# A change to a kernel

A Trainium2 kernel in Tile. Each change is traced through the code before it is run; then its result is given, and at the end why.

## The inputs

From the reference program:

~~~python
D_MODEL = 1024
BATCH = 1
SEQ = 512
DEPTH = 1
DEC_BATCH = 1
DEC_SEQ = 1024
PAST_LEN = 128
D_MIX = D_MODEL
D_ATTN = D_MIX // 2
D_POOL = D_MIX - D_ATTN
HEAD_DIM = 64
N_HEADS = D_ATTN // HEAD_DIM
N_KV_HEADS = 2
GROUP = N_HEADS // N_KV_HEADS
D_Q = N_HEADS * HEAD_DIM
D_KV = N_KV_HEADS * HEAD_DIM
POOL_WINDOWS = (2, 4, 8, 16)
N_POOL_GROUPS = len(POOL_WINDOWS)
POOL_GROUP_DIM = D_POOL // N_POOL_GROUPS
D_IN = D_Q + 2 * D_KV + D_POOL
D_FF = 4 * D_MODEL
GRID_W = 64
ROPE_THETA = 10000.0
Q_BLOCK = 128
EPS = 1e-6
N_MOD = 6
kernel_name = "hymba_attn_pool_encoder"
_first_inputs = setup_inputs
_drawn_inputs = setup_inputs
def setup_inputs(seed: int = 0) -> dict:
    key = jax.random.key(seed)
    ks = jax.random.split(key, 20)
    f32 = jnp.float32
    def nrm(k, shape, scale):
        return jax.random.normal(k, shape, f32) * scale
    def gain(k, shape):
        return 1.0 + 0.02 * jax.random.normal(k, shape, f32)
    return {
        "x_prompt": nrm(ks[0], (BATCH, SEQ, D_MODEL), 1.0),
        "x_sample": nrm(ks[1], (DEC_BATCH, DEC_SEQ, D_MODEL), 1.0),
        "c_prompt": nrm(ks[2], (BATCH, D_MODEL), 1.0),
        "c_sample": nrm(ks[3], (DEC_BATCH, D_MODEL), 1.0),
        "w_ada": nrm(ks[4], (DEPTH, D_MODEL, N_MOD * D_MODEL), 0.5 * D_MODEL ** -0.5),
        "b_ada": nrm(ks[5], (DEPTH, N_MOD * D_MODEL), 0.01),
        "g_pre_mix": gain(ks[6], (DEPTH, D_MODEL)),
        "g_post_mix": gain(ks[7], (DEPTH, D_MODEL)),
        "g_pre_mlp": gain(ks[8], (DEPTH, D_MODEL)),
        "g_post_mlp": gain(ks[9], (DEPTH, D_MODEL)),
        "w_in": nrm(ks[10], (DEPTH, D_MODEL, D_IN), D_MODEL ** -0.5),
        "g_q": gain(ks[11], (DEPTH, HEAD_DIM)),
        "g_k": gain(ks[12], (DEPTH, HEAD_DIM)),
        "w_pool": nrm(ks[13], (DEPTH, N_POOL_GROUPS, POOL_GROUP_DIM, POOL_GROUP_DIM), POOL_GROUP_DIM ** -0.5),
        "pool_scale": gain(ks[14], (DEPTH, D_POOL)),
        "w_out": nrm(ks[15], (DEPTH, D_MIX, D_MODEL), D_MIX ** -0.5),
        "w_ff1": nrm(ks[16], (DEPTH, D_MODEL, D_FF), D_MODEL ** -0.5),
        "w_ff2": nrm(ks[17], (DEPTH, D_FF, D_MODEL), D_FF ** -0.5),
    }
def setup_inputs(seed=0):
    import zlib
    import numpy as np
    out = dict(_first_inputs(seed))
    spreads = {}
    factors = {'b_ada': 3.901,
     'g_pre_mix': 8.0,
     'g_post_mix': 23.143,
     'g_pre_mlp': 98.729,
     'g_post_mlp': 105.773,
     'g_q': 118.64,
     'g_k': 121.396,
     'pool_scale': 68.161}
    for name, (base, spread) in spreads.items():
        noise = np.random.default_rng([zlib.crc32(name.encode()), seed]).standard_normal(out[name].shape)
        drawn = base * np.exp(spread * noise) if base else spread * noise
        out[name] = __import__('jax').numpy.asarray(drawn.astype(out[name].dtype))
    for name, factor in factors.items():
        out[name] = (out[name] * factor).astype(out[name].dtype)
    return out
def setup_inputs(seed=0):
    import zlib
    import numpy as np
    out = dict(_drawn_inputs(seed))
    spreads = {}
    factors = {'g_pre_mlp': 2.675, 'g_post_mlp': 2.771, 'g_q': 8.0, 'g_k': 8.0}
    for name, (base, spread) in spreads.items():
        noise = np.random.default_rng([zlib.crc32(name.encode()), seed]).standard_normal(out[name].shape)
        drawn = base * np.exp(spread * noise) if base else spread * noise
        out[name] = __import__('jax').numpy.asarray(drawn.astype(out[name].dtype))
    for name, factor in factors.items():
        out[name] = (out[name] * factor).astype(out[name].dtype)
    return out
~~~

## The kernel

This version passes the check below.

~~~python
from contextlib import ExitStack
import concourse.bass as bass
import concourse.tile as tile
from concourse import mybir
from concourse._compat import with_exitstack
F32 = mybir.dt.float32
F32R = mybir.dt.float32r
I32 = mybir.dt.int32
BF16 = mybir.dt.bfloat16
AF = mybir.ActivationFunctionType
AL = mybir.AluOpType
AX = mybir.AxisListType
PSUM = bass.MemoryType.PSUM
KB = 8
NFB = 32
EPS = 1e-6
PG = ()
MAGIC = float(0x5F3759DF)
V_GPM, V_GQM, V_GPL, V_GQL, V_PS, V_B, V_C = 0, 8, 16, 24, 32, 36, 84
NV = 100
def weave(fg, bgs):
    credit = [0.0] * len(bgs)
    for _ in fg:
        for i, (bg, rate) in enumerate(bgs):
            credit[i] += rate
            while credit[i] >= 1.0:
                credit[i] -= 1.0
                next(bg, None)
def drain(g):
    for _ in g:
        pass
def chain(*gs):
    for g in gs:
        yield from g
@with_exitstack
def hymba_encoder_layer(ctx, tc, xp, xs, ns_, vec, gqk, rope, edge, ident_in, w_ada_c,
                        w_in_k, w_in, w_pool, w_out, w_ff1, w_ff2, yp, ys):
    nc = tc.nc
    T = {0: 512, 1: 1024}
    NH = {0: 1, 1: 2}
    X = {0: xp, 1: xs}
    Y = {0: yp, 1: ys}
    def open_pool(name, bufs=1, **kw):
        g = tc.tile_pool(name=name, bufs=bufs, reuse_waits="tile", **kw)
        p = g.__enter__()
        return p, (lambda: g.__exit__(None, None, None))
    def open_each(prefix, n, **kw):
        ps = [open_pool(f"{prefix}{i}", **kw) for i in range(n)]
        def close():
            for _, c in reversed(ps):
                c()
        return [p for p, _ in ps], close
    const = ctx.enter_context(tc.tile_pool(name="const", bufs=1))
    rpool = ctx.enter_context(tc.tile_pool(name="rpool", bufs=2))
    st_p = ctx.enter_context(tc.tile_pool(name="stats", bufs=2))
    dram = ctx.enter_context(tc.tile_pool(name="dram", bufs=1, space=bass.MemoryType.DRAM))
    ps_mm = ctx.enter_context(tc.tile_pool(name="ps_mm", bufs=2, space=PSUM))
    ps_s = ctx.enter_context(tc.tile_pool(name="ps_s", bufs=1, space=PSUM))
    ps_t = ctx.enter_context(tc.tile_pool(name="ps_t", bufs=2, space=PSUM))
    ps_x = ctx.enter_context(tc.tile_pool(name="ps_x", bufs=1, space=PSUM))
    ps_m = ctx.enter_context(tc.tile_pool(name="ps_m", bufs=1, space=PSUM))
    q_d = {c: dram.tile([4, 64, 2, 2, T[c]], F32, name=f"q_d{c}") for c in (0, 1)}
    a_d = {c: dram.tile([4, 2, 2, 64, T[c]], F32, name=f"a_d{c}") for c in (0, 1)}
    p_d = {c: dram.tile([4, 128, T[c]], F32, name=f"p_d{c}") for c in (0, 1)}
    x1_d = {c: dram.tile([8, 128, T[c]], F32, name=f"x1_d{c}") for c in (0, 1)}
    dma = nc.sync.dma_start
    put = nc.scalar.dma_start
    vt = const.tile([128, NV], F32, name="vt")
    dma(vt, vec)
    ident = const.tile([128, 128], F32, name="ident")
    dma(ident, ident_in)
    ones = const.tile([128, 128], F32, name="ones")
    nc.vector.memset(ones, 1.0)
    mod = const.tile([128, 48, 2], F32, name="mod")
    a_mix = const.tile([128, KB, 2], F32, name="a_mix")
    a_mlp = const.tile([128, KB, 2], F32, name="a_mlp")
    gg_mix = const.tile([128, KB, 2], F32, name="gg_mix")
    gg_mlp = const.tile([128, KB, 2], F32, name="gg_mlp")
    edge_t = const.tile([128, 4, 2, 8], F32, name="edge_t")
    wp = const.tile([128, 4, 128], F32, name="wp")
    def bvec(off, n):
        return vt[:, off:off + n].unsqueeze(2).to_broadcast([128, n, 2])
    sc = const.tile([128, 2, KB], F32, name="sc")
    cvt = vt[:, V_C:V_C + 16].rearrange("p (c k) -> p c k", c=2)
    nc.scalar.activation(out=sc, in_=cvt, func=AF.Exp, scale=-1.0)
    nc.vector.tensor_scalar(sc, sc, 1.0, None, op0=AL.add)
    nc.vector.reciprocal(sc, sc)
    nc.vector.tensor_tensor(sc, sc, cvt, AL.mult)
    def load_raw(src, n=1024):
        r = rpool.tile([128, 1024], F32, tag="raw", name="raw")
        dma(r[:, :n], src)
        return r
    wp_ = [None]
    def load_w(src, n=1024, dst=None):
        r = load_raw(src, n)
        if dst is None:
            fh, fl = (wp_[0].tile([128, 1024], F32R, tag=t, name=t)[:, :n] for t in ("wh", "wl"))
        else:
            fh, fl = dst()
        nc.scalar.activation(out=fh, in_=r[:, :n], func=AF.Copy)
        nc.vector.tensor_tensor(fl, r[:, :n], fh.bitcast(F32), AL.subtract)
        return tuple(f.rearrange("p (k m) -> p k m", m=128) for f in (fh, fl))
    w_seq = []
    w_ready = []
    AHEAD = 2
    def next_w():
        while w_seq and len(w_ready) < AHEAD + 1:
            w_ready.append(load_w(*w_seq.pop(0)))
        return w_ready.pop(0)
    def mm_tile():
        return ps_mm.tile([128, 512], F32, tag="mm", name="mm")
    def block(ps, wh, wl, acts, ks=range(KB)):
        for i, k in enumerate(ks):
            ah, al = acts[k]
            nc.tensor.matmul(ps, lhsT=wh[:, k, :], rhs=ah, start=(i == 0), stop=False)
            nc.tensor.matmul(ps, lhsT=wh[:, k, :], rhs=al, start=False, stop=False)
            nc.tensor.matmul(ps, lhsT=wl[:, k, :], rhs=ah, start=False, stop=(i == len(ks) - 1))
            if i % 2 or i == len(ks) - 1:
                yield
    def rsqrt_small(out, ms, shape, pool, tag):
        t = pool.tile(shape, F32, tag=tag + "t", name="rs_t")
        nc.vector.tensor_scalar(out.bitcast(I32), ms.bitcast(I32), -0.5, MAGIC, op0=AL.mult, op1=AL.add)
        for _ in range(3):
            nc.vector.tensor_tensor(t, out, out, AL.mult)
            nc.vector.scalar_tensor_tensor(t, t, -0.5, ms, op0=AL.mult, op1=AL.mult)
            nc.vector.scalar_tensor_tensor(out, t, 1.5, out, op0=AL.add, op1=AL.mult)
    def norm_bc(ms, n=4):
        rs = st_p.tile([128, n], F32, tag="nv_rs", name="nv_rs")
        rsqrt_small(rs, ms, [128, n], st_p, "nv")
        r = ps_m.tile([128, n * 128], F32, tag="m", name="nv_r")
        for j in range(n):
            nc.tensor.matmul(r[:, j * 128:(j + 1) * 128], lhsT=rs[:, j:j + 1].to_broadcast([128, 128]),
                             rhs=ident, start=True, stop=True)
        rt = st_p.tile([128, n * 128], F32, tag="nv_R", name="nv_R")
        nc.scalar.activation(out=rt, in_=r, func=AF.Copy)
        return rt
    def square_sums(m, sq, first, last):
        n = m.shape[1]
        for j in range(n):
            nc.tensor.matmul(m[:, j, :], lhsT=sq[:, j * 128:(j + 1) * 128], rhs=ones[:, 0:m.shape[2]],
                             start=first and j == 0, stop=last and j == n - 1)
    def sums_tile(n=4):
        return ps_m.tile([128, n, 128], F32, tag="m", name="nv_m")
    def norm_sums(m):
        n = m.shape[1]
        ms = st_p.tile([128, n], F32, tag="nv_ms", name="nv_ms")
        nc.vector.tensor_scalar(ms, m[:, :, 0], 1.0 / 1024.0, EPS, op0=AL.mult, op1=AL.add)
        return norm_bc(ms, n)
    def norm_vec(sqs):
        m = sums_tile(sqs[0].shape[1] // 128)
        for i, sq in enumerate(sqs):
            square_sums(m, sq, i == 0, i == len(sqs) - 1)
        return norm_sums(m)
    def sumsq_add(ss, src, m, eng):
        sq = ss if m == 0 else st_p.tile([128, 512], F32, tag="sq", name="sq")[:, :src.shape[-1]]
        nc.scalar.activation(out=sq, in_=src, func=AF.Square)
        if 0 < m < KB - 1:
            eng.tensor_tensor(ss, ss, sq, AL.add)
        return sq
    def modulate(xt, R, a, sh, hh, hl):
        nc.vector.tensor_tensor(xt, xt, R, AL.mult)
        nc.scalar.activation(out=xt, in_=xt, func=AF.Identity, bias=sh, scale=a)
        nc.scalar.activation(out=hh, in_=xt, func=AF.Copy)
        nc.vector.tensor_tensor(hl, xt, hh.bitcast(F32), AL.subtract)
    def gemv_part(c, jb, r, cb, out):
        nc.vector.tensor_tensor_reduce(out=out, in0=r, in1=cb, op0=AL.mult, op1=AL.add,
                                       scale=1.0, scalar=0.0, accum_out=mod[:, jb, c:c + 1])
    def mod_mix(c, k):
        mc = mod[:, k:k + 9:8, c]
        nc.vector.tensor_tensor(mc, mc, vt[:, V_B + k:V_B + k + 9:8], AL.add)
        nc.vector.scalar_tensor_tensor(a_mix[:, k, c:c + 1], mod[:, 8 + k, c:c + 1], 1.0,
                                       vt[:, V_GPM + k:V_GPM + k + 1], op0=AL.add, op1=AL.mult)
    def gemv_cols(c, cb, lo=16, hi=48, pool=None, on_pool=()):
        for jb in range(lo, hi):
            if pool is None:
                r = load_raw(w_ada_c[jb])
            else:
                r = pool.tile([128, 1024], F32, tag="g", name="g", bufs=1)
                dma(r, w_ada_c[jb])
            if jb % 8 in on_pool:
                nc.gpsimd.tensor_tensor(r, r, cb, AL.mult)
                yield
                with tc.issue_after(last_act[0]):
                    nc.scalar.activation(out=r, in_=r, func=AF.Copy, accum_out=mod[:, jb, c:c + 1])
            else:
                gemv_part(c, jb, r, cb, r)
            if jb % 8 == 7:
                j0 = jb - 7
                mc = mod[:, j0:j0 + 8, c]
                nc.vector.tensor_tensor(mc, mc, vt[:, V_B + j0:V_B + j0 + 8], AL.add)
                if j0 == 16:
                    nc.vector.tensor_tensor(gg_mix[:, :, c], mc, vt[:, V_GQM:V_GQM + 8], AL.mult)
                if j0 == 32:
                    nc.vector.scalar_tensor_tensor(a_mlp[:, :, c], mc, 1.0, vt[:, V_GPL:V_GPL + 8],
                                                   op0=AL.add, op1=AL.mult)
                if j0 == 40:
                    nc.vector.tensor_tensor(gg_mlp[:, :, c], mc, vt[:, V_GQL:V_GQL + 8], AL.mult)
            yield
    def make_cb(c, cb):
        for hf in range(2):
            m = ps_m.tile([128, 512], F32, tag="m", name="cbm")
            for k in range(4):
                kb = hf * 4 + k
                nc.tensor.matmul(m[:, k * 128:(k + 1) * 128],
                                 lhsT=sc[:, c, kb:kb + 1].to_broadcast([128, 128]), rhs=ident,
                                 start=True, stop=True)
            nc.scalar.activation(out=cb[:, hf * 512:(hf + 1) * 512], in_=m, func=AF.Copy)
    attc, attc_close = open_pool("attc", side="right")
    inp, inp_close = open_pool("inp", side="right")
    attp, attp_close = open_pool("attp", side="right")
    pq, pq_close = open_pool("pq", side="right")
    pa, pa_close = open_pool("pa")
    pb, pb_close = open_pool("pb")
    pc, pc_close = open_each("pc", 3)
    pd, pd_close = open_pool("pd")
    ac = {0: attp, 1: attc}
    vst = {c: ac[c].tile([128, T[c] // 128, 2, 2, 64], F32R, name=f"vst{c}") for c in (1, 0)}
    kst = {c: ac[c].tile([128, 2, T[c]], F32, name=f"kst{c}") for c in (1, 0)}
    cb0 = inp.tile([128, 1024], F32, name="cb0")
    tabs = inp.tile([128, 4, 8, 64], F32, name="tabs")
    def tmp(name, tag):
        return inp.tile([128, 512], F32, tag=tag, name=name, bufs=1 if tag == "ub" else 2)
    def setup_rest():
        dma(edge_t, edge)
        dma(wp.rearrange("p g d -> p (g d)"), w_pool)
        gt = tmp("gt", "y")
        dma(gt[:, 0:128], gqk.partition_broadcast(128))
        nc.vector.tensor_scalar(gt[:, 0:64], gt[:, 0:64], 0.125, None, op0=AL.mult)
        cst = tmp("cs", "t2")
        dma(cst, rope)
        cs = cst.rearrange("p (a b d) -> p a b d", a=2, b=8)
        def gb(lo):
            return gt[:, lo:lo + 32].unsqueeze(1).to_broadcast([128, 8, 32])
        for qk in range(2):
            o = 64 * qk
            nc.gpsimd.tensor_tensor(tabs[:, 2 * qk, :, 0:32], cs[:, 0], gb(o), AL.mult)
            nc.gpsimd.tensor_tensor(tabs[:, 2 * qk, :, 32:64], cs[:, 0], gb(o + 32), AL.mult)
            nc.gpsimd.tensor_scalar(tabs[:, 2 * qk + 1, :, 0:32], cs[:, 1], -1.0, None, op0=AL.mult)
            nc.gpsimd.tensor_tensor(tabs[:, 2 * qk + 1, :, 0:32], tabs[:, 2 * qk + 1, :, 0:32], gb(o + 32), AL.mult)
            nc.gpsimd.tensor_tensor(tabs[:, 2 * qk + 1, :, 32:64], cs[:, 1], gb(o), AL.mult)
    R_t = {}
    h_t = {}
    n_post = [0]
    s2 = ps_s.tile([128, 1024], F32, tag="s", name="s2")
    def pre_norm(hf):
        ms = st_p.tile([128, 4], F32, tag="pn_ms", name="pn_ms")
        for j in range(4):
            x = raw_tile()
            dma(x, ns_[hf * 4 + j])
            nc.scalar.activation(out=x, in_=x, func=AF.Square, accum_out=ms[:, j:j + 1])
            yield
        nc.vector.tensor_scalar(ms, ms, 1.0 / 1024.0, EPS, op0=AL.mult, op1=AL.add)
        R_t[1, hf] = norm_bc(ms)
        yield
    def raw_tile():
        return rpool.tile([128, 1024], F32, tag="raw", name="raw")
    def make_h(c, hf, pool):
        R = R_t[c, hf]
        for k in range(KB):
            hh = pool[k].tile([128, 512], F32R, name=f"hh{hf}_{k}")
            hl = pool[k].tile([128, 512], F32R, name=f"hl{hf}_{k}")
            if k % 2 == 0:
                x2 = raw_tile().rearrange("p (k t) -> p k t", k=2)
                dma(x2, X[c][k:k + 2, :, hf * 512:(hf + 1) * 512].rearrange("k p t -> p k t"))
            modulate(x2[:, k % 2], R, a_mix[:, k, c:c + 1], mod[:, k, c:c + 1], hh, hl)
            h_t[c, hf, k] = (hh, hl)
            yield
    last_act = [None]
    def evac(ps, t=None):
        t = st_p.tile([128, 512], F32, tag="ss", name="xT") if t is None else t
        last_act[0] = nc.scalar.activation(out=t, in_=ps, func=AF.Copy).ins
        return t
    def natural(xT, pool=None, tag="t", out=None):
        t = (pool or ps_t).tile([128, 512], F32, tag=tag, name="nat") if out is None else out
        for j in range(4):
            nc.tensor.transpose(t[:, j * 128:(j + 1) * 128], xT[:, j * 128:(j + 1) * 128], ident)
        return t
    def qk_post(c, hf, xT, blk):
        is_q = blk < 4
        n_post[0] += 1
        t = natural(xT, ps_m, "m") if n_post[0] % 2 else natural(xT, out=s2[:, 512:1024])
        yield
        sq = st_p.tile([128, 512], F32, tag="sq", name="sqh")
        nc.scalar.activation(out=sq, in_=t, func=AF.Square)
        ms = st_p.tile([128, 8], F32, tag="qms", name="qms")
        nc.vector.tensor_reduce(ms, sq.rearrange("p (g d) -> p g d", d=64), AX.X, AL.add)
        nc.vector.tensor_scalar(ms, ms, 1.0 / 64.0, EPS, op0=AL.mult, op1=AL.add)
        rs = st_p.tile([128, 8], F32, tag="qrs", name="qrs")
        rsqrt_small(rs, ms, [128, 8], st_p, "q")
        yield
        y = tmp("y", "y")
        nc.vector.tensor_tensor(y.rearrange("p (g d) -> p g d", d=64), t.rearrange("p (g d) -> p g d", d=64),
                                rs.unsqueeze(2).to_broadcast([128, 8, 64]), AL.mult)
        b0 = hf * 4
        tC = tabs[:, 0 if is_q else 2, b0:b0 + 4, :].unsqueeze(2).to_broadcast([128, 4, 2, 64])
        tS = tabs[:, 1 if is_q else 3, b0:b0 + 4, :].unsqueeze(2).to_broadcast([128, 4, 2, 64])
        t2 = tmp("t2", "t2")
        y4, b4 = (z.rearrange("p (j h d) -> p j h d", j=4, h=2) for z in (y, t2))
        nc.vector.tensor_tensor(b4[:, :, :, 0:32], y4[:, :, :, 32:64], tS[:, :, :, 0:32], AL.mult)
        nc.vector.tensor_tensor(b4[:, :, :, 32:64], y4[:, :, :, 0:32], tS[:, :, :, 32:64], AL.mult)
        nc.vector.tensor_tensor(y4, y4, tC, AL.mult)
        nc.vector.tensor_tensor(y, y, t2, AL.add)
        yield
        tt = natural(y)
        hl = inp.tile([128, 2, 512], F32R, tag="rh", name="rh", bufs=2)
        nc.scalar.activation(out=hl[:, 0], in_=tt, func=AF.Copy)
        nc.vector.tensor_tensor(hl[:, 1], tt, hl[:, 0].bitcast(F32), AL.subtract)
        sl = slice(hf * 512, (hf + 1) * 512)
        if is_q:
            for h in range(2):
                put(q_d[c][blk, :, h, :, sl], hl[h * 64:h * 64 + 64].bitcast(F32))
        else:
            for p in range(2):
                for h in range(2):
                    put(kst[c][p * 64:p * 64 + 64, h, sl], hl[h * 64:h * 64 + 64, p].bitcast(F32))
        yield
    def v_post(c, hf, xT):
        t = natural(xT)
        tv = t.rearrange("p (j h d) -> p j h d", j=4, h=2)
        vh = vst[c][:, hf * 4:hf * 4 + 4, :, 0, :]
        vl = vst[c][:, hf * 4:hf * 4 + 4, :, 1, :]
        nc.scalar.activation(out=vh, in_=tv, func=AF.Copy)
        nc.vector.tensor_tensor(vl, tv, vh.bitcast(F32), AL.subtract)
        yield
    u_t = {}
    def u_evac(c, hf, ps, g):
        n = T[c]
        if hf == 0:
            u = pq.tile([128, 8 + 512 + 8], F32, name=f"up{g}") if c == 0 else \
                inp.tile([128, 8 + 1024 + 8], F32, tag="u", name="u", bufs=1)
            nc.gpsimd.memset(u[:, 0:8], 0.0)
            nc.gpsimd.memset(u[:, 8 + n:16 + n], 0.0)
            u_t[c, g] = u
        nc.scalar.activation(out=u_t[c, g][:, 8 + hf * 512:8 + (hf + 1) * 512], in_=ps, func=AF.Copy)
    def u_post(c, g):
        u = u_t[c, g]
        w = 2 << g
        hw = w // 2
        for f in range(NH[c]):
            t0 = f * 512
            cur, off, width, step = u, 8 + t0 - hw, 512 + w - 1, 1
            for lv in range(g + 1):
                width -= step
                nx = inp.tile([128, 528], F32, tag=f"pl{lv % 2}", name="pl", bufs=1)
                (nc.gpsimd if c and lv == 0 else nc.vector).tensor_tensor(nx[:, :width], cur[:, off:off + width],
                                                              cur[:, off + step:off + step + width], AL.add)
                cur, off = nx, 0
                step *= 2
                yield
            mx = tmp("mx", "ub")
            uc = u[:, 8 + t0:8 + t0 + 512]
            nc.vector.scalar_tensor_tensor(mx, cur[:, :512], 1.0 / w, uc, op0=AL.mult, op1=AL.subtract)
            if f == 0:
                nc.vector.tensor_tensor(mx[:, 0:hw], cur[:, 0:hw], edge_t[:, g, 0, 0:hw], AL.mult)
                nc.vector.tensor_tensor(mx[:, 0:hw], mx[:, 0:hw], uc[:, 0:hw], AL.subtract)
            if f == NH[c] - 1 and hw > 1:
                e0 = 512 - (hw - 1)
                nc.vector.tensor_tensor(mx[:, e0:512], cur[:, e0:512], edge_t[:, g, 1, 0:hw - 1], AL.mult)
                nc.vector.tensor_tensor(mx[:, e0:512], mx[:, e0:512], uc[:, e0:512], AL.subtract)
            for _ in range(1 + 2 * c):
                yield
            pp = ps_m.tile([128, 512], F32, tag="m", name="pp")
            nc.tensor.matmul(pp, lhsT=wp[:, g, :], rhs=mx, start=True, stop=True)
            po = st_p.tile([128, 512], F32, tag="sq", name="po")
            nc.scalar.activation(out=po, in_=pp, func=AF.Copy, scale=vt[:, V_PS + g:V_PS + g + 1])
            put(p_d[c][g, :, t0:t0 + 512], po)
            yield
    STRIPES = (4, 5, 0, 1, 2, 3, 6, 7, 8, 9)
    def in_proj_p():
        pss = [mm_tile() for _ in range(2)]
        pss += [ps_t.tile([128, 512], F32, tag="t", name="tb") for _ in range(2)]
        pss += [s2[:, 0:512], s2[:, 512:1024], ps_x.tile([128, 512], F32, tag="x", name="xb")]
        hp = []
        ss = st_p.tile([128, 512], F32, tag="ss", name="ss")
        for k in range(KB):
            t = pd.tile([128, 512], F32, name=f"hp{k}")
            dma(t, xp[k])
            hp.append(t)
        for k in range(KB):
            if k == 0:
                nc.scalar.activation(out=ss, in_=hp[k], func=AF.Square)
            else:
                sq = st_p.tile([128, 512], F32, tag="sq", name="sq")
                nc.scalar.activation(out=sq, in_=hp[k], func=AF.Square)
                nc.vector.tensor_tensor(ss, ss, sq, AL.add)
        R = norm_vec([ss])
        make_cb(0, cb0)
        make_cb(1, cb1)
        for k in range(KB):
            g = []
            for jb in (k, 8 + k):
                r = pa.tile([128, 1024], F32, tag="ga", name="ga", bufs=5)
                dma(r, w_ada_c[jb])
                junk = inp.tile([128, 1024], BF16, tag="u", name="junk", bufs=1)
                gemv_part(0, jb, r, cb0, junk)
                g.append((jb, r))
            w = pb.tile([128, 7, 128], F32, name=f"pw{k}")
            dma(w.rearrange("p b m -> p (b m)"), w_in_k[k])
            mod_mix(0, k)
            nc.vector.tensor_tensor(hp[k], hp[k], R, AL.mult)
            nc.scalar.activation(out=hp[k], in_=hp[k], func=AF.Identity, bias=mod[:, k, 0:1], scale=a_mix[:, k, 0:1])
            for i in range(7):
                nc.tensor.matmul(pss[i], lhsT=w[:, i, :], rhs=hp[k], start=(k == 0), stop=(k == KB - 1))
                yield
            for jb, r in g:
                gemv_part(1, jb, r, cb1, r)
            mod_mix(1, k)
        xs_ = {}
        for i in (2, 3, 0, 4, 5, 1):
            xs_[STRIPES[i]] = evac(pss[i], pq.tile([128, 512], F32, name=f"xp{i}"))
        u_evac(0, 0, pss[6], 0)
        yield
        posts.append(qk_post(0, 0, xs_[4], 4))
        posts.append(qk_post(0, 0, xs_[0], 0))
        posts.append(v_post(0, 0, xs_[5]))
        posts.append(u_post(0, 0))
        rp = run_posts()
        for g in range(1, 4):
            w = pc[g - 1].tile([128, 8, 128], F32, name=f"pu{g}")
            dma(w, w_in[6 + g].rearrange("p k m -> p (k m)"))
            ps = mm_tile()
            for k in range(KB):
                nc.tensor.matmul(ps, lhsT=w[:, k, :], rhs=hp[k], start=(k == 0), stop=(k == KB - 1))
                if k % 2:
                    next(rp, None)
                yield
            u_evac(0, 0, ps, g)
            posts.append(u_post(0, g))
        for b in (1, 2, 3):
            posts.append(qk_post(0, 0, xs_[b], b))
        for _ in rp:
            yield
    S_IN = (4, 5, 9, 0, 8, 1, 7, 2, 6, 3)
    def in_proj_s():
        pend = []
        ws = {}
        for blk, hf in [(b, f) for f in range(2) for b in S_IN[:3]] + [(b, f) for b in S_IN[3:] for f in range(2)]:
            if hf == 0:
                ws[blk] = next_w()
            wh, wl = ws[blk]
            ps = mm_tile()
            for _ in block(ps, wh, wl, [h_t[1, hf, k] for k in range(KB)]):
                if pend and next(pend[0], 1) == 1:
                    pend.pop(0)
                yield
            if blk < 5:
                pend.append(qk_post(1, hf, evac(ps), blk))
            elif blk == 5:
                pend.append(v_post(1, hf, evac(ps)))
            else:
                u_evac(1, hf, ps, blk - 6)
                if hf == 1:
                    pend.append(u_post(1, blk - 6))
        while pend:
            drain(pend.pop(0))
            yield
    def attention(c, pool):
        n = T[c]
        nkb = n // 128
        ns = n // 512
        units = [(qb, j) for j in range(4) for qb in range(nkb)]
        state = {}
        def qk(u, h):
            qb, j = units[u]
            kv = j // 2
            if h == 0:
                qc = 1
                if qb % qc == 0:
                    q2 = pool.tile([128, 2, 2, qc * 128], F32, tag="q", name="q", bufs=2)
                    for dup in range(2):
                        dma(q2[dup * 64:dup * 64 + 64],
                                            q_d[c][j, :, :, :, qb * 128:(qb + qc) * 128])
                    state["q"] = q2
                q = state["q"][:, :, :, qb % qc * 128:qb % qc * 128 + 128].bitcast(F32R)
                ph = pool.tile([128, nkb, 2, 128], F32R, tag="ph", name="ph", bufs=2)
                pl = pool.tile([128, nkb, 2, 128], F32R, tag="pl", name="pl", bufs=2)
                state[u] = {"q": q, "ph": ph, "pl": pl}
            q = state[u]["q"]
            s = ps_s.tile([128, 1024], F32, tag="s", name="s") if c else s2
            for f in range(ns):
                for p in range(2):
                    nc.tensor.matmul(s[:, f * 512:(f + 1) * 512], lhsT=q[:, h, p, :],
                                     rhs=kst[c][:, kv, f * 512:(f + 1) * 512].bitcast(F32R),
                                     start=(p == 0), stop=(p == 1))
            mx = st_p.tile([128, 1], F32, tag="amx", name="amx", bufs=3)
            den = st_p.tile([128, 1], F32, tag="aden", name="aden", bufs=3)
            nc.vector.tensor_reduce(mx, s[:, :n], AX.X, AL.max, negate=True)
            pr = pool.tile([128, n], F32, tag="p", name="p", bufs=3)
            nc.scalar.activation(out=pr, in_=s[:, :n], func=AF.Exp, bias=mx, accum_out=den)
            nc.vector.reciprocal(den, den)
            nc.vector.tensor_scalar(pr, pr, den, None, op0=AL.mult)
            state[u][h] = pr
        def tr(u, h, f):
            pr = state[u][h]
            t = ps_t.tile([128, 4, 128], F32, tag="t", name="pT")
            for k in range(4):
                nc.tensor.transpose(t[:, k, :], pr[:, (4 * f + k) * 128:(4 * f + k + 1) * 128], ident)
            hi = state[u]["ph"][:, 4 * f:4 * f + 4, h, :]
            lo = state[u]["pl"][:, 4 * f:4 * f + 4, h, :]
            nc.scalar.activation(out=hi, in_=t, func=AF.Copy)
            nc.vector.tensor_tensor(lo, t, hi.bitcast(F32), AL.subtract)
        def pv(u):
            qb, j = units[u]
            kv = j // 2
            st = state.pop(u)
            x = ps_x.tile([128, 2, 128], F32, tag="x", name="x")
            for k in range(nkb):
                v = vst[c][:, k, kv].rearrange("p a d -> p (a d)")
                nc.tensor.matmul(x, lhsT=v, rhs=st["ph"][:, k], start=(k == 0), stop=False)
                nc.tensor.matmul(x, lhsT=v, rhs=st["pl"][:, k], start=False, stop=(k == nkb - 1))
                if k % 4 == 3:
                    yield
            ao = pool.tile([128, 2, 128], F32, tag="ao", name="ao", bufs=2)
            nc.scalar.activation(out=ao, in_=x, func=AF.Copy)
            put(a_d[c][j].rearrange("h p d t -> (p d) h t")[:, :, qb * 128:(qb + 1) * 128], ao)
        nu = len(units)
        for i in range(2 * nu + 3):
            if i < 2 * nu:
                qk(i // 2, i % 2)
                yield
            if 1 <= i <= 2 * nu:
                for f in range(ns):
                    tr((i - 1) // 2, (i - 1) % 2, f)
                    yield
            if i >= 3 and i % 2 == 1:
                yield from pv((i - 3) // 2)
    ss_t = {}
    acc = {}
    hb = {}
    ring = [[], 0]
    land_ = [None, 0]
    def land():
        return land_[0].tile([128, 512], F32, tag="x", name="x", bufs=land_[1])
    def pair():
        pools, n = ring
        ring[1] += 1
        n %= sum(b for _, b in pools)
        for i, (pool, b) in enumerate(pools):
            if n < b:
                return tuple(pool.tile([128, 512], F32R, tag=f"f{t}{i}", name=f"f{t}", bufs=b) for t in "hl")
            n -= b
    def hi_lo(c, hf):
        return [(t[:, 0], t[:, 1]) for t in hb[c, hf]]
    def out_proj(c, hf):
        sl = slice(hf * 512, (hf + 1) * 512)
        acts = {}
        for k in (4, 5, 6, 7, 0, 1, 2, 3):
            if k < 4:
                if k < 2:
                    r, r2 = acc[c, hf][2 * k:2 * k + 2]
                else:
                    t = raw_tile()
                    r, r2 = t[:, 0:512], t[:, 512:1024]
                for p, z in enumerate((r, r2)):
                    for h in range(2):
                        dma(z[h * 64:h * 64 + 64], a_d[c][k, h, p, :, sl])
                nc.gpsimd.tensor_tensor(r, r, r2, AL.add)
            else:
                r = acc[c, hf][k]
                dma(r, p_d[c][k - 4, :, sl])
            hh, hl = pair()
            nc.scalar.activation(out=hh, in_=r, func=AF.Copy)
            nc.vector.tensor_tensor(hl, r, hh.bitcast(F32), AL.subtract)
            acts[k] = (hh, hl)
        yield
        ss = st_p.tile([128, 512], F32, tag="ss", name="ss")
        for m in range(KB):
            wh, wl = next_w()
            ps = mm_tile()
            yield from block(ps, wh, wl, acts, ks=(4, 5, 6, 7, 0, 1, 2, 3))
            nc.scalar.activation(out=acc[c, hf][m], in_=ps, func=AF.Copy)
            sq = sumsq_add(ss, acc[c, hf][m], m, nc.gpsimd)
        ss_t[c, hf] = ss, sq
    def out_post(c, hf):
        sl = slice(hf * 512, (hf + 1) * 512)
        R = norm_vec(ss_t[c, hf])
        yield
        sqs = []
        if c == 0:
            sums = sums_tile()
        else:
            ss = st_p.tile([128, 512], F32, tag="ss", name="ss2")
        for m in range(KB):
            mx = acc[c, hf][m]
            xt = land()
            dma(xt, X[c][m, :, sl])
            nc.vector.scalar_tensor_tensor(mx, mx, gg_mix[:, m, c:c + 1], R, op0=AL.mult, op1=AL.mult)
            (nc.gpsimd if m % 2 and c == 0 else nc.vector).tensor_tensor(mx, mx, xt, AL.add)
            put(x1_d[c][m, :, sl], mx)
            if c == 0:
                nc.scalar.activation(out=xt, in_=mx, func=AF.Square)
                sqs.append(xt)
                if m > 1:
                    square_sums(sums, sqs[m - 2], m == 2, False)
            else:
                sq = sumsq_add(ss, mx, m, nc.gpsimd)
            yield
        if c == 0:
            for m in (KB - 2, KB - 1):
                square_sums(sums, sqs[m], False, m == KB - 1)
            R2 = norm_sums(sums)
        else:
            R2 = norm_vec([ss, sq])
        yield
        for m, (hh, hl) in enumerate(hi_lo(c, hf)):
            modulate(acc[c, hf][m], R2, a_mlp[:, m, c:c + 1], mod[:, 24 + m, c:c + 1], hh, hl)
            yield
    def ffn_ops(c, groups, split):
        allh = [(hf, 0, 512) for hf in range(NH[c])]
        ops = []
        g0 = done = 0
        def ff1(fb, hfs):
            ops.append(((w_ff1[fb],), fb, None, hfs))
        for gi, G in enumerate(groups):
            first, last = gi == 0, gi == len(groups) - 1
            if first and split:
                for h in allh:
                    for fb in range(G):
                        ff1(fb, [h])
                done = G
            while done < min(g0 + G + 1, NFB):
                ff1(done, allh)
                done += 1
            if last and split:
                for h in allh[:-1] + [(NH[c] - 1, 0, 256), (NH[c] - 1, 256, 256)]:
                    for m in range(KB):
                        w = None
                        if h[0] == 0:
                            w = (w_ff2[m, :, g0:g0 + G, :], G * 128) + \
                                ((lambda m=m: tuple(hb[c, 0][m][:, i, :G * 128] for i in range(2)),) if m > 2 else ())
                        ops.append((w, None, (m, g0, G, first, last), [h]))
            else:
                for m in range(KB):
                    ops.append(((w_ff2[m, :, g0:g0 + G, :], G * 128), None, (m, g0, G, first, last), allh))
            g0 += G
        return ops
    def ffn(c, pool, ops, fin, last_group):
        f_t = {}
        kept = {}
        for w, fb, cols, hfs in ops:
            if w is None:
                wh, wl = kept[cols[0]]
            else:
                wh, wl = next_w()
            for hf, t0, n in hfs:
                ps = mm_tile()[:, :n]
                if fb is not None:
                    yield from block(ps, wh, wl, hi_lo(c, hf))
                    r = land() if c == 0 else pool.tile([128, 512], F32, tag="r", name="r", bufs=2)
                    fh, fl = pair()
                    last_act[0] = nc.scalar.activation(out=r, in_=ps, func=AF.Relu).ins
                    nc.scalar.activation(out=fh, in_=r, func=AF.Square)
                    nc.gpsimd.tensor_tensor(r, r, r, AL.mult)
                    nc.vector.tensor_tensor(fl, r, fh.bitcast(F32), AL.subtract)
                    f_t[fb, hf] = (fh, fl)
                    continue
                m, g0, G, first, last = cols
                if last and (m, hf) == (0, 0):
                    last_group()
                sl = slice(t0, t0 + n)
                a = acc[c, hf][m][:, sl]
                yield from block(ps, wh, wl, [tuple(f[:, sl] for f in f_t[g0 + i, hf]) for i in range(G)], range(G))
                if first:
                    nc.scalar.activation(out=a, in_=ps, func=AF.Copy)
                else:
                    nc.vector.tensor_tensor(a, a, ps, AL.add)
                if last:
                    kept[m] = wh, wl
                    if m == 0 and t0 == 0:
                        ss_t[c, hf] = st_p.tile([128, 512], F32, tag="ss", name="ssf")
                    ss = ss_t[c, hf][:, sl]
                    sq = sumsq_add(ss, a, m, nc.vector)
                    if m == KB - 1:
                        fin((c, hf, [ss, sq], t0, n))
    def finish(c, hf, sqs, t0=0, n=512, lands=4):
        sl = slice(hf * 512 + t0, hf * 512 + t0 + n)
        g = 512 // n
        steps = range(0, KB, g)
        xts = {}
        def load(m):
            xts[m] = land()
            dma(xts[m].rearrange("p (m t) -> p m t", m=g), x1_d[c][m:m + g, :, sl].rearrange("m p t -> p m t"))
        for m in steps[:lands]:
            load(m)
        R = norm_vec(sqs)
        yield
        for m in steps:
            if m not in xts:
                load(m)
            for i in range(g):
                a = acc[c, hf][m + i][:, t0:t0 + n]
                xt = xts[m][:, i * n:i * n + n]
                out = a if g == 1 else xt
                gg = gg_mlp[:, m + i, c:c + 1]
                if (m + i) % (2 if g == 1 else 3) == 1:
                    nc.scalar.activation(out=a, in_=a, func=AF.Copy, scale=gg)
                    nc.gpsimd.tensor_tensor(a, a, R, AL.mult)
                    nc.gpsimd.tensor_tensor(out, a, xt, AL.add)
                else:
                    nc.vector.scalar_tensor_tensor(a, a, gg, R, op0=AL.mult, op1=AL.mult)
                    nc.vector.tensor_tensor(out, a, xt, AL.add)
                yield
                yield
            dma(Y[c][m:m + g, :, sl].rearrange("m p t -> p m t"),
                (a if g == 1 else xts[m]).rearrange("p (m t) -> p m t", m=g))
    posts = []
    def run_posts():
        while posts:
            for _ in posts.pop(0):
                yield
    cb1 = pa.tile([128, 1024], F32, name="cb1")
    ip = in_proj_p()
    for _ in range(20):
        next(ip)
    setup_rest()
    weave(ip, [(chain(pre_norm(0), pre_norm(1)), 0.32)])
    for z in (pd_close, pc_close, pb_close, pa_close):
        z()
    pq_close()
    wpool = ctx.enter_context(tc.tile_pool(name="wpool", bufs=3, reuse_waits="tile"))
    wp_[0] = wpool
    hs0, hs0_close = open_each("hs0", KB)
    hs1, hs1_close = open_each("hs1", KB)
    drain(make_h(1, 0, hs0))
    w_seq += [(w_in[b],) for b in S_IN]
    w_seq += [(w_out[m],) for m in range(KB)]
    p_ops = ffn_ops(0, [7, 7, 6, 6, 6], False)
    w_seq += [op[0] for op in p_ops]
    w_seq += [(w_out[m],) for _ in range(2) for m in range(KB)]
    s_ops = ffn_ops(1, [5, 5, 5, 5, 4, 4, 4], True)
    w_seq += [op[0] for op in s_ops if op[0]]
    for _ in range(3):
        w_ready.append(load_w(*w_seq.pop(0)))
    drain(make_h(1, 1, hs1))
    att0, att0_close = open_pool("att0", side="right")
    bg = attention(0, att0)
    gv = gemv_cols(0, cb0, 16, 40, inp, PG)
    weave(in_proj_s(), [(bg, 1.35), (gv, 0.2)])
    drain(bg)
    drain(gv)
    att0_close()
    attp_close()
    inp_close()
    hs1_close()
    hs0_close()
    def hb_tiles(pools, name):
        return [p.tile([128, 2, 512], F32R, name=f"{name}{i}") for i, p in enumerate(pools)]
    def acc_tiles(pools, name):
        return [p.tile([128, 512], F32, name=f"{name}{i}") for i, p in enumerate(pools)]
    ea, ea_close = open_each("ea", KB)
    eb, eb_close = open_each("eb", KB)
    hb[0, 0] = hb[1, 1] = hb_tiles(ea, "hA")
    acc[0, 0] = acc[1, 1] = acc_tiles(eb, "accA")
    f0, f0_close = open_pool("f0")
    ring[:] = [(f0, 8)], 0
    land_[:] = f0, 4
    att1, att1_close = open_pool("att1", side="right")
    bg = attention(1, att1)
    cb = f0.tile([128, 1024], F32, name="cb")
    weave(out_proj(0, 0), [(bg, 0.5)])
    def gemv_rest():
        make_cb(0, cb)
        yield from gemv_cols(0, cb, 40)
        make_cb(1, cb)
        yield from gemv_cols(1, cb)
    gv = gemv_rest()
    fin = []
    weave(out_post(0, 0), [(bg, 1.5)])
    weave(ffn(0, f0, p_ops, fin.append, lambda: None), [(bg, 1.0), (gv, 0.2)])
    drain(bg)
    drain(gv)
    att1_close()
    attc_close()
    f0_close()
    fa, fa_close = open_pool("fa", side="right")
    ed, ed_close = open_each("ed", KB, side="right")
    fb, fb_close = open_pool("fb", side="right")
    ec, ec_close = open_each("ec", KB)
    f1, f1_close = open_pool("f1")
    hb[1, 0] = hb_tiles(ec, "hB")
    acc[1, 0] = acc_tiles(ed, "accB")
    ring[:] = [(fa, 8), (fb, 4)], 0
    land_[:] = f1, 4
    weave(out_proj(1, 0), [(finish(*fin.pop()), 0.7)])
    weave(out_proj(1, 1), [(out_post(1, 0), 0.7)])
    op = out_post(1, 1)
    fin = []
    right = [fb_close]
    def last_group():
        right.pop()()
        fx, fx_close = open_pool("fx", side="right")
        right.append(fx_close)
        land_[:] = fx, 8
    def finished(a):
        fin.append(finish(*a, lands=8))
    for _ in chain(ffn(1, f1, s_ops, finished, last_group), [0]):
        next(op, None)
        if fin and next(fin[0], 1) == 1:
            fin.pop(0)
    drain(op)
    for f in fin:
        drain(f)
    for z in (f1_close, ec_close, right[0], ed_close, fa_close, eb_close, ea_close):
        z()
_ORDER = ["xp", "xs", "ns_", "vec", "gqk", "rope", "edge", "ident", "w_ada_c", "w_in_k", "w_in", "w_pool",
          "w_out", "w_ff1", "w_ff2"]
def _layout(i):
    import numpy as np
    def a(name):
        return np.asarray(i[name])
    def cols(v):
        return v.reshape(-1, 128).T
    def xt(v):
        return v[0].T.reshape(8, 128, -1)
    def stat(w):
        k, m = w.shape
        return w.reshape(k // 128, 128, m // 128, 128).transpose(2, 1, 0, 3)
    w_ada = a("w_ada")[0]
    w_in = a("w_in")[0]
    rows = (np.arange(1024) // 64).astype(np.float32)
    colp = (np.arange(1024) % 64).astype(np.float32)
    inv = (np.float32(1.0) / (np.float32(10000.0) ** (np.arange(16, dtype=np.float32) / np.float32(16)))).astype(np.float32)
    ang = np.concatenate([rows[:, None] * inv, colp[:, None] * inv], axis=1).astype(np.float32)
    rope = np.stack([np.cos(ang), np.sin(ang)]).astype(np.float32).reshape(2, 8, 128, 32).transpose(2, 0, 1, 3)
    edge = np.ones((128, 4, 2, 8), np.float32)
    for g in range(4):
        hw = 1 << g
        for t in range(hw):
            edge[:, g, 0, t] = np.float32(1.0) / np.float32(t + hw)
        for t in range(hw - 1):
            edge[:, g, 1, t] = np.float32(1.0) / np.float32(2 * hw - 1 - t)
    out = {
        "xp": xt(a("x_prompt")), "xs": xt(a("x_sample")),
        "ns_": a("x_sample")[0].reshape(8, 128, 1024),
        "vec": np.concatenate([cols(a(n)[0]) for n in ("g_pre_mix", "g_post_mix", "g_pre_mlp", "g_post_mlp",
                                                       "pool_scale", "b_ada", )]
                              + [cols(a("c_prompt")[0]), cols(a("c_sample")[0])], axis=1),
        "gqk": np.concatenate([a("g_q")[0], a("g_k")[0]]).reshape(1, 128)[0],
        "rope": rope.reshape(128, 512), "edge": edge, "ident": np.eye(128, dtype=np.float32),
        "w_ada_c": w_ada.T.reshape(48, 128, 1024),
        "w_in_k": w_in[:, np.concatenate([np.arange(128) + 128 * b for b in (4, 5, 0, 1, 2, 3, 6)])]
        .reshape(8, 128, 896),
        "w_in": stat(w_in), "w_pool": a("w_pool")[0].transpose(1, 0, 2).reshape(128, 512),
        "w_out": stat(a("w_out")[0]), "w_ff1": stat(a("w_ff1")[0]), "w_ff2": stat(a("w_ff2")[0]),
    }
    return {k: np.ascontiguousarray(v) for k, v in out.items()}
def kernel(**inputs):
    import numpy as np
    import concourse.bacc as bacc
    from concourse.bass_utils import run_bass_kernel_spmd
    arrs = _layout(inputs)
    nc = bacc.Bacc("TRN2", target_bir_lowering=False, num_devices=1)
    feed, args = {}, []
    for n in _ORDER:
        feed[f"in_{n}"] = arrs[n]
        args.append(nc.dram_tensor(f"in_{n}", arrs[n].shape, mybir.dt.from_np(arrs[n].dtype), kind="ExternalInput").ap())
    for n, t in (("yp", 512), ("ys", 1024)):
        args.append(nc.dram_tensor(f"out_{n}", (8, 128, t), F32, kind="ExternalOutput").ap())
    with tile.TileContext(nc) as tc:
        hymba_encoder_layer(tc, *args)
    r = run_bass_kernel_spmd(nc, [feed], core_ids=[0])
    res = r.results[0]
    return tuple(np.ascontiguousarray(res[f"out_{n}"].reshape(1024, t).T[None])
                 for n, t in (("yp", 512), ("ys", 1024)))
~~~

## The check

Each version is built for the chip and then run in the instruction-level simulator with its race detector on. The run must end, and the outputs must be finite and agree with the reference within bounds. A version can fail by a data race, a semaphore race, a deadlock, NaN or inf, wrong values, a read of memory that it has not written, or a refusal by the build. The simulator fills memory that was never written with NaN and refuses most reads of bytes that still belong to an earlier tile. Tile gives a tile its slot at its first write; tiles of one tag take their slots in the order in which the code first writes them, while other ready work may be reordered; a deadlock over slots is found when the kernel is built.

## Change 1, to the kernel above

~~~diff
--- before.py
+++ after.py
@@ -14,7 +14,6 @@
 KB = 8
 NFB = 32
 EPS = 1e-6
-PG = ()
 MAGIC = float(0x5F3759DF)
 V_GPM, V_GQM, V_GPL, V_GQL, V_PS, V_B, V_C = 0, 8, 16, 24, 32, 36, 84
 NV = 100
@@ -163,27 +162,23 @@
         nc.scalar.activation(out=hh, in_=xt, func=AF.Copy)
         nc.vector.tensor_tensor(hl, xt, hh.bitcast(F32), AL.subtract)
     def gemv_part(c, jb, r, cb, out):
-        nc.vector.tensor_tensor_reduce(out=out, in0=r, in1=cb, op0=AL.mult, op1=AL.add,
-                                       scale=1.0, scalar=0.0, accum_out=mod[:, jb, c:c + 1])
+        return nc.vector.tensor_tensor_reduce(out=out, in0=r, in1=cb, op0=AL.mult, op1=AL.add,
+                                              scale=1.0, scalar=0.0, accum_out=mod[:, jb, c:c + 1])
     def mod_mix(c, k):
         mc = mod[:, k:k + 9:8, c]
         nc.vector.tensor_tensor(mc, mc, vt[:, V_B + k:V_B + k + 9:8], AL.add)
         nc.vector.scalar_tensor_tensor(a_mix[:, k, c:c + 1], mod[:, 8 + k, c:c + 1], 1.0,
                                        vt[:, V_GPM + k:V_GPM + k + 1], op0=AL.add, op1=AL.mult)
-    def gemv_cols(c, cb, lo=16, hi=48, pool=None, on_pool=()):
+    def gemv_cols(c, cb, lo=16, hi=48, pool=None):
         for jb in range(lo, hi):
             if pool is None:
                 r = load_raw(w_ada_c[jb])
             else:
                 r = pool.tile([128, 1024], F32, tag="g", name="g", bufs=1)
                 dma(r, w_ada_c[jb])
-            if jb % 8 in on_pool:
-                nc.gpsimd.tensor_tensor(r, r, cb, AL.mult)
-                yield
-                with tc.issue_after(last_act[0]):
-                    nc.scalar.activation(out=r, in_=r, func=AF.Copy, accum_out=mod[:, jb, c:c + 1])
-            else:
-                gemv_part(c, jb, r, cb, r)
+            ins = gemv_part(c, jb, r, cb, r)
+            if pool is not None:
+                tc.keep_in_program_order(ins)
             if jb % 8 == 7:
                 j0 = jb - 7
                 mc = mod[:, j0:j0 + 8, c]
@@ -265,10 +260,9 @@
             modulate(x2[:, k % 2], R, a_mix[:, k, c:c + 1], mod[:, k, c:c + 1], hh, hl)
             h_t[c, hf, k] = (hh, hl)
             yield
-    last_act = [None]
     def evac(ps, t=None):
         t = st_p.tile([128, 512], F32, tag="ss", name="xT") if t is None else t
-        last_act[0] = nc.scalar.activation(out=t, in_=ps, func=AF.Copy).ins
+        nc.scalar.activation(out=t, in_=ps, func=AF.Copy)
         return t
     def natural(xT, pool=None, tag="t", out=None):
         t = (pool or ps_t).tile([128, 512], F32, tag=tag, name="nat") if out is None else out
@@ -359,7 +353,7 @@
                 nc.vector.tensor_tensor(mx[:, e0:512], mx[:, e0:512], uc[:, e0:512], AL.subtract)
             for _ in range(1 + 2 * c):
                 yield
-            pp = ps_m.tile([128, 512], F32, tag="m", name="pp")
+            pp = ps_t.tile([128, 512], F32, tag="t", name="pp")
             nc.tensor.matmul(pp, lhsT=wp[:, g, :], rhs=mx, start=True, stop=True)
             po = st_p.tile([128, 512], F32, tag="sq", name="po")
             nc.scalar.activation(out=po, in_=pp, func=AF.Copy, scale=vt[:, V_PS + g:V_PS + g + 1])
@@ -432,7 +426,7 @@
             yield
     S_IN = (4, 5, 9, 0, 8, 1, 7, 2, 6, 3)
     def in_proj_s():
-        pend = []
+        pend, pend_u = [], []
         ws = {}
         for blk, hf in [(b, f) for f in range(2) for b in S_IN[:3]] + [(b, f) for b in S_IN[3:] for f in range(2)]:
             if hf == 0:
@@ -440,19 +434,24 @@
             wh, wl = ws[blk]
             ps = mm_tile()
             for _ in block(ps, wh, wl, [h_t[1, hf, k] for k in range(KB)]):
-                if pend and next(pend[0], 1) == 1:
-                    pend.pop(0)
+                for q in (pend, pend_u, pend_u):
+                    if q and next(q[0], 1) == 1:
+                        q.pop(0)
                 yield
             if blk < 5:
                 pend.append(qk_post(1, hf, evac(ps), blk))
             elif blk == 5:
                 pend.append(v_post(1, hf, evac(ps)))
             else:
+                while pend_u and hf == 0:
+                    drain(pend_u.pop(0))
                 u_evac(1, hf, ps, blk - 6)
                 if hf == 1:
-                    pend.append(u_post(1, blk - 6))
-        while pend:
-            drain(pend.pop(0))
+                    pend_u.append(u_post(1, blk - 6))
+        while pend or pend_u:
+            for q in (pend, pend_u):
+                if q and next(q[0], 1) == 1:
+                    q.pop(0)
             yield
     def attention(c, pool):
         n = T[c]
@@ -488,7 +487,10 @@
             pr = pool.tile([128, n], F32, tag="p", name="p", bufs=3)
             nc.scalar.activation(out=pr, in_=s[:, :n], func=AF.Exp, bias=mx, accum_out=den)
             nc.vector.reciprocal(den, den)
-            nc.vector.tensor_scalar(pr, pr, den, None, op0=AL.mult)
+            if h == 0:
+                nc.scalar.activation(out=pr, in_=pr, func=AF.Copy, scale=den)
+            else:
+                nc.vector.tensor_scalar(pr, pr, den, None, op0=AL.mult)
             state[u][h] = pr
         def tr(u, h, f):
             pr = state[u][h]
@@ -648,7 +650,7 @@
                     yield from block(ps, wh, wl, hi_lo(c, hf))
                     r = land() if c == 0 else pool.tile([128, 512], F32, tag="r", name="r", bufs=2)
                     fh, fl = pair()
-                    last_act[0] = nc.scalar.activation(out=r, in_=ps, func=AF.Relu).ins
+                    nc.scalar.activation(out=r, in_=ps, func=AF.Relu)
                     nc.scalar.activation(out=fh, in_=r, func=AF.Square)
                     nc.gpsimd.tensor_tensor(r, r, r, AL.mult)
                     nc.vector.tensor_tensor(fl, r, fh.bitcast(F32), AL.subtract)
@@ -734,8 +736,10 @@
     drain(make_h(1, 1, hs1))
     att0, att0_close = open_pool("att0", side="right")
     bg = attention(0, att0)
-    gv = gemv_cols(0, cb0, 16, 40, inp, PG)
-    weave(in_proj_s(), [(bg, 1.35), (gv, 0.2)])
+    gv = gemv_cols(0, cb0, 16, 40, inp)
+    gv = chain([0] * 6, gv)
+    bg = chain([0] * 6, bg)
+    weave(in_proj_s(), [(bg, 1.2), (gv, 0.3)])
     drain(bg)
     drain(gv)
     att0_close()
~~~

### Trace

1. The hunks, in order.
 - `PG` goes.
 - `gemv_part` returns its instruction.
 - `gemv_cols` loses `on_pool`, and for a given pool calls `tc.keep_in_program_order(ins)`. It touches tag "g" (one slot), `cb0` and `mod`.
 - `last_act` goes from the setup, `evac` and `ffn`.
 - `pp` moves from `ps_m` tag "m" (one slot) to `ps_t` tag "t" (two slots).
 - `in_proj_s` splits its queue into `pend` and `pend_u`, and drains `pend_u` before a new `u`.
 - The h == 0 softmax scaling goes from VectorE to ScalarE, on `pr` and `den`.
 - `gv` and `bg` each get six empty steps in front, and the rates become 1.2 and 0.3.

2. Names first. `PG` was read only in `gv = gemv_cols(0, cb0, 16, 40, inp, PG)`, which now passes five arguments to a five-parameter function. `last_act` was read only in the removed `issue_after` branch, and its three writers are gone too. `gemv_rest` calls `gemv_cols(0, cb, 40)` and `gemv_cols(1, cb)`, where `pool` is None. `ins` is defined there and unused. No dangling name remains.

3. `PG` was `()`, so `jb % 8 in on_pool` was never true and every column already took `gemv_part`. The arithmetic is unchanged. For jb=16, `dma(r, ...)` writes "g", the reduce reads r and cb0 and writes r and `mod[:, 16, 0:1]`. Then jb=17 takes the only slot after that reduce. Each tile is finished within its own step.

4. `tc.keep_in_program_order(ins)`: does the method exist, and does it take the builder's return value or its `.ins`? The removed code gave `issue_after` a `.ins`. The printed lines do not define this method, and the Trainium skill does not say. This stays a small open risk. If it does what its name says, can pinning make a cycle? A pinned reduce follows VectorE work written earlier. Its inputs are the DMA of r, whose slot was freed by the previous reduce, and `cb0`, written in `in_proj_p`. All are earlier in the code, so program order satisfies these edges.

5. `pp` in `ps_t`, first in the prompt phase. `pss` holds both "t" slots during `in_proj_p`. The loop `for i in (2, 3, 0, 4, 5, 1)` evacuates pss[2] and pss[3] before `posts.append(u_post(0, 0))`. Then `pp` is allocated, written by one matmul and read by the `po` activation with no yield between. The other "t" users, `natural(y)`, `v_post` and `tr`, also open and finish within one step. No "t" tile is held across a yield once posts begin. The shape [128, 512] F32 is 2 KiB, one bank, the same as the tag's other tiles.

6. Why the move matters: the first stage of `qk_post` opens `t` in `ps_m` on odd counts and reads it in stages two and three. With two queues, `pp` in the single slot "m" could have been written between them, with `t`'s reads coming later. Now `u_post` does not touch "m", and neither `attention(0)` nor `gemv_cols` does. `make_cb` runs elsewhere. Even counts use `s2[:, 512:1024]`, while attention(0) writes `s[:, 0:512]`, the other bank. Only `pend[0]` is advanced, so two `qk_post` bodies never overlap.

7. Are other tags broken by the interleaving? "ub" (one slot) is held across three yields, and "pl0"/"pl1" across level yields, but only by `u_post`, and only `pend_u[0]` runs. "y" and "t2" belong to `qk_post` in this phase. "sq" has two slots, and each use opens and closes inside one stage. "rh" belongs to `qk_post`, and its `put` calls are in the same stage.

8. The "u" slot (one). Order: (4,0),(5,0),(9,0),(4,1),(5,1),(9,1),(0,0),(0,1),(8,0),(8,1)... Block (9,0) writes u for g=3 and (9,1) its second half, then `u_post(1, 3)` is queued. It has 2 × (4 levels + 3 + 1) = 16 yields. Blocks (0,0) and (0,1) each make 4 × 2 = 8 calls, so all 16 are reached. The 17th call pops it in (8,0). Were it late, `while pend_u and hf == 0: drain(...)` would finish it before `u_evac` opens the new u. For g=2 there are 14 yields and (1,0),(1,1) supply 16 calls. g=1 has 12 and g=0 has 10, g=0 being last. During a drain only the current `ps` is open, of two "mm" slots.

9. The "ss" slots (two) for `xT`. A `qk_post` needs 5 calls to pop, and a block gives 4. After (0,1), q(0,0) has made its 4 yields and q(0,1) is queued. Block (8,0) pops the first and runs stages one to three of the second, reading its xT. Block (8,1) ends it. Block (1,0) appends and (1,1) reads that xT at once. The same holds for 2. For 3, the last block leaves q(3,0) past its first stage and q(3,1) queued, which the tail loop runs. At most one xT is ever unread when another is opened. For (4,0), (5,0): v5 is read in (9,0). No third live tile appears.

10. The tail: `while pend or pend_u` advances each and pops on 1, so both empty. `next(q[0], 1)` yields None until the end, never 1, so nothing is dropped. `kst[1]`, `vst[1]`, `q_d[1]` and `p_d[1]` are complete before the closes.

11. The h == 0 scaling: `activation(out=pr, in_=pr, func=AF.Copy, scale=den)`. The Trainium skill's page "ScalarE: Activation LUTs" allows a [128,1] per-partition pointer scale, and `u_post` uses that form with Copy. `den` is the Exp's sum, inverted by VectorE. The Copy reads it across engines, which Tile orders by a semaphore. "aden" has three slots and is read inside the same call. In place over `pr` is elementwise, with equal addresses. The value is the same product in fp32.

12. The empty steps: `chain([0] * 6, gv)` binds the old object before rebinding, so there is no self-reference. Attention(0) has 32 + 32 + 16 = 80 steps plus 6, against 1.2 × 80 = 96 from the blocks. gv has 24 + 6 = 30 steps against about 24 plus the tail. `drain(gv)` finishes it before `inp_close()`, and `gg_mix` for c=0 is ready before `out_post(0, 0)`. Attention(0) inputs were all written in `in_proj_p`, so the delay exposes nothing.

13. Weighing: no fault follows from the printed lines. The riskiest new access is `u_post` running beside `qk_post`, on the "u" slot and in PSUM. It is closed by `while pend_u and hf == 0:` and by `pp = ps_t.tile(...)` being used up within one step. What remains is the unseen builder method with its argument form. The forecast is that it passes.

Verdict before the run: it passes the check (chance of passing: 85 in 100).

### Result

The version passed the check.

## Why change 1 passed

A near version deadlocked:

~~~text
DeadlockException: Deadlock detected!
Tile u_2353 (needed by I-2354, InstMemset from kernel.py::344) is waiting for a slot of tag 'u' (without tag= or offset=, a tile's tag is its name) of pool 'inp' (bufs=1); all of that tag's slots are held by u_1913.
Tile mx_2550 (needed by I-2551, InstTensorScalarPtr from kernel.py::365) is waiting for a slot of tag 'ub' of pool 'inp' (bufs=1); all of that tag's slots are held by mx_2396.
Tile mm_2449 (needed by I-2450, InstMatmult from kernel.py::72) is waiting for a slot of tag 'mm' (without tag= or offset=, a tile's tag is its name) of pool 'ps_mm' (bufs=2); all of that tag's slots are held by mm_2250, mm_2357.
[cut]
~~~

From that version to this one (the hunks that bear on the fault; 15 others are left out):

~~~diff
--- before.py
+++ after.py
@@ -15,6 +15,4 @@
 NFB = 32
 EPS = 1e-6
-PG = ()
-LIN = True
 MAGIC = float(0x5F3759DF)
 V_GPM, V_GQM, V_GPL, V_GQL, V_PS, V_B, V_C = 0, 8, 16, 24, 32, 36, 84
@@ -65,16 +63,4 @@
     p_d = {c: dram.tile([4, 128, T[c]], F32, name=f"p_d{c}") for c in (0, 1)}
     x1_d = {c: dram.tile([8, 128, T[c]], F32, name=f"x1_d{c}") for c in (0, 1)}
-    pe_last = [None]
-    class PE:
-        def __getattr__(self, n):
-            f = getattr(nc.tensor, n)
-            def g(*a, **k):
-                r = f(*a, **k)
-                if pe_last[0] is not None and LIN:
-                    tc.add_manual_dep(r.ins, pe_last[0], mybir.DependencyInfo(mybir.DependencyClass.NoSync, mybir.DependencyReason.DATA), reason="order")
-                pe_last[0] = r.ins.name
-                return r
-            return g
-    tensor = PE()
     dma = nc.sync.dma_start
     put = nc.scalar.dma_start
@@ -126,7 +112,7 @@
         for i, k in enumerate(ks):
             ah, al = acts[k]
-            tensor.matmul(ps, lhsT=wh[:, k, :], rhs=ah, start=(i == 0), stop=False)
-            tensor.matmul(ps, lhsT=wh[:, k, :], rhs=al, start=False, stop=False)
-            tensor.matmul(ps, lhsT=wl[:, k, :], rhs=ah, start=False, stop=(i == len(ks) - 1))
+            nc.tensor.matmul(ps, lhsT=wh[:, k, :], rhs=ah, start=(i == 0), stop=False)
+            nc.tensor.matmul(ps, lhsT=wh[:, k, :], rhs=al, start=False, stop=False)
+            nc.tensor.matmul(ps, lhsT=wl[:, k, :], rhs=ah, start=False, stop=(i == len(ks) - 1))
             if i % 2 or i == len(ks) - 1:
                 yield
@@ -373,6 +354,6 @@
             for _ in range(1 + 2 * c):
                 yield
-            pp = ps_m.tile([128, 512], F32, tag="m", name="pp")
-            tensor.matmul(pp, lhsT=wp[:, g, :], rhs=mx, start=True, stop=True)
+            pp = ps_t.tile([128, 512], F32, tag="t", name="pp")
+            nc.tensor.matmul(pp, lhsT=wp[:, g, :], rhs=mx, start=True, stop=True)
             po = st_p.tile([128, 512], F32, tag="sq", name="po")
             nc.scalar.activation(out=po, in_=pp, func=AF.Copy, scale=vt[:, V_PS + g:V_PS + g + 1])
@@ -446,5 +427,5 @@
     S_IN = (4, 5, 9, 0, 8, 1, 7, 2, 6, 3)
     def in_proj_s():
-        pend = []
+        pend, pend_u = [], []
         ws = {}
         for blk, hf in [(b, f) for f in range(2) for b in S_IN[:3]] + [(b, f) for b in S_IN[3:] for f in range(2)]:
@@ -454,6 +435,7 @@
             ps = mm_tile()
             for _ in block(ps, wh, wl, [h_t[1, hf, k] for k in range(KB)]):
-                if pend and next(pend[0], 1) == 1:
-                    pend.pop(0)
+                for q in (pend, pend_u, pend_u):
+                    if q and next(q[0], 1) == 1:
+                        q.pop(0)
                 yield
             if blk < 5:
@@ -462,9 +444,13 @@
                 pend.append(v_post(1, hf, evac(ps)))
             else:
+                while pend_u and hf == 0:
+                    drain(pend_u.pop(0))
                 u_evac(1, hf, ps, blk - 6)
                 if hf == 1:
-                    pend.append(u_post(1, blk - 6))
-        while pend:
-            drain(pend.pop(0))
+                    pend_u.append(u_post(1, blk - 6))
+        while pend or pend_u:
+            for q in (pend, pend_u):
+                if q and next(q[0], 1) == 1:
+                    q.pop(0)
             yield
     def attention(c, pool):
~~~

Most easily broken is the one slot of tag "u". Each `u` must lose its last reader in `u_post` before the next `u_evac` memsets.

In the near version `u_post` shared `pend` with `qk_post`, one call per yield. By count, block (7,0) writes its `u` (likely u_2353) when `u_post(1, 2)` has had one call. The `PE` class also chained every matmul in code order. The `pp` matmul that frees mx_2396 was written after I-2450, the first matmul of mm_2449. I-2450 waits for mm_2250 or mm_2357, whose evacuations write u_2353. That tile waits for u_1913, whose remaining readers include those behind mx_2550, which waits for mx_2396. The message prints the slot waits; the link through the PE order comes from the code.

Here `for q in (pend, pend_u, pend_u)` gives 8 calls a block. `u_post(1, 3)` needs 16 yields and gets 16 calls in (0,0) and (0,1), then ends in (8,0). The later ones need 14, 12 and 10. So `while pend_u and hf == 0` finds nothing left and is a backstop. The passing kernel also had the late `u_post`; likely its unchained PE order protected it, since `pp` could run before I-2450's counterpart. The split queue alone, with the PE order still chained, is not run.

On a chip. No chip run of this version is shown, and a pass in the simulator leaves that open.

The trace in hindsight. The forecast was right. Step 8 decided it, by running the "u" slot against 16, 14, 12 and 10 yields; recounted, these hold, as do the 80 attention steps and 30 gemv steps. Step 13 names the `while pend_u` line as the closure, though step 8's own count shows the doubled `pend_u` entry already suffices. Step 4 rested on an unseen method; the pass settles that `tc.keep_in_program_order` exists, accepts the builder's return value and makes no cycle here.

To carry over. When generators share a one-slot tag, count their calls against the point where the next tile of that tag is written, and check whether any forced engine order puts the old tile's last release behind work that waits for the new one.
